# A change to a kernel

A Trainium2 kernel in Tile. Each change is traced through the code before it is run; then its result is given, and at the end why.

## The inputs

From the reference program:

~~~python
D_MODEL = 1024
BATCH = 1
SEQ = 1024
DEPTH = 2
GRID_W = 64
CTX_LEN = 256
N_EVEN = (DEPTH + 1) // 2
N_ODD = DEPTH // 2
DEEPNORM_ALPHA = (2 * DEPTH) ** 0.25
DEEPNORM_BETA = (8 * DEPTH) ** -0.25
LN_EPS = 1e-6
RMS_EPS = 1e-6
LRU_WIDTH = D_MODEL
LRU_HEADS = 16
LRU_HEAD_DIM = LRU_WIDTH // LRU_HEADS
CONV_W = 4
LRU_C = 8.0
FNET_GROUPS = 4
FNET_WIDTH = D_MODEL // 2
FNET_GROUP_DIM = FNET_WIDTH // FNET_GROUPS
MIX0_WIDTH = LRU_WIDTH + FNET_WIDTH
IN0_WIDTH = 2 * MIX0_WIDTH
MLA_HEADS = 16
Q_LORA = 256
KV_LORA = 128
QK_NOPE = 64
QK_ROPE = 32
V_DIM = 64
QK_DIM = QK_NOPE + QK_ROPE
MLA_WIDTH = MLA_HEADS * V_DIM
IN1_WIDTH = Q_LORA + KV_LORA + QK_ROPE + MLA_WIDTH
ROPE_PAIRS = QK_ROPE // 4
ROPE_THETA = 10000.0
ATTN_SCALE = QK_DIM ** -0.5
Q_BLOCK = 128
kernel_name = 'hybrid_rglru_fnet_mla_dit'
_drawn_inputs = setup_inputs
def setup_inputs(seed: int = 0) -> dict:
    key = jax.random.key(seed)
    keys = iter(jax.random.split(key, 40))
    def normal(shape, scale):
        return jax.random.normal(next(keys), shape, jnp.float32) * scale
    D = D_MODEL
    a0 = jax.random.uniform(next(keys), (N_EVEN, 2, LRU_WIDTH), jnp.float32, 0.9, 0.999)
    s = a0 ** (1.0 / LRU_C)
    lru_lambda = jnp.log(s) - jnp.log1p(-s)
    return {
        'x': normal((BATCH, SEQ, D), 1.0),
        'c': normal((BATCH, D), 1.0),
        'ctx': normal((BATCH, CTX_LEN, D), 1.0),
        'c_ctx': normal((D,), 1.0),
        'ada_w': normal((DEPTH, D, 3 * D), D ** -0.5),
        'ada_b': normal((DEPTH, 3 * D), 0.02),
        'ln_g': 1.0 + normal((DEPTH, D), 0.02),
        'ln_b': normal((DEPTH, D), 0.02),
        'w_in_rf': normal((N_EVEN, D, IN0_WIDTH), D ** -0.5),
        'conv_w': normal((N_EVEN, CONV_W, LRU_WIDTH), CONV_W ** -0.5),
        'conv_b': normal((N_EVEN, LRU_WIDTH), 0.02),
        'lru_gate_w': normal((N_EVEN, 2, 2, LRU_HEADS, LRU_HEAD_DIM, LRU_HEAD_DIM), LRU_HEAD_DIM ** -0.5),
        'lru_gate_b': normal((N_EVEN, 2, 2, LRU_WIDTH), 0.02),
        'lru_lambda': lru_lambda,
        'fnet_w': normal((N_EVEN, FNET_GROUPS, FNET_GROUP_DIM, FNET_GROUP_DIM), FNET_GROUP_DIM ** -0.5),
        'fnet_b': normal((N_EVEN, FNET_WIDTH), 0.02),
        'w_out_rf': normal((N_EVEN, MIX0_WIDTH, D), MIX0_WIDTH ** -0.5 * DEEPNORM_BETA),
        'w_in_mla': normal((N_ODD, D, IN1_WIDTH), D ** -0.5),
        'q_norm_g': 1.0 + normal((N_ODD, Q_LORA), 0.02),
        'kv_norm_g': 1.0 + normal((N_ODD, KV_LORA), 0.02),
        'w_uq': normal((N_ODD, Q_LORA, MLA_HEADS * QK_DIM), Q_LORA ** -0.5),
        'w_ukv': normal((N_ODD, KV_LORA, MLA_HEADS * (QK_NOPE + V_DIM)), KV_LORA ** -0.5),
        'w_out_mla': normal((N_ODD, MLA_WIDTH, D), MLA_WIDTH ** -0.5 * DEEPNORM_BETA),
    }
def setup_inputs(seed=0):
    import zlib
    import numpy as np
    out = dict(_drawn_inputs(seed))
    spreads = {}
    factors = {'lru_gate_b': 8.0, 'fnet_b': 8.0, 'q_norm_g': 8.0, 'kv_norm_g': 8.0}
    for name, (base, spread) in spreads.items():
        noise = np.random.default_rng([zlib.crc32(name.encode()), seed]).standard_normal(out[name].shape)
        drawn = base * np.exp(spread * noise) if base else spread * noise
        out[name] = jnp.asarray(drawn.astype(out[name].dtype))
    for name, factor in factors.items():
        out[name] = (out[name] * factor).astype(out[name].dtype)
    return out
~~~

## The kernel

This version passes the check below. Parts that the changes do not touch are left out, as marked.

~~~python
from contextlib import ExitStack
import numpy as np
import concourse.bass as bass
import concourse.tile as tile
from concourse import mybir
F32 = mybir.dt.float32
F32R = mybir.dt.float32r
AF = mybir.ActivationFunctionType
ALU = mybir.AluOpType
AX = mybir.AxisListType
PSUM = bass.MemoryType.PSUM
DRAM = bass.MemoryType.DRAM
P = 128
D = 1024
NC = 256
NL = 1024
T = NC + NL
KT = D // P
NT = T // P
H = 16
ALPHA = 4.0 ** 0.25
SCALE = 96.0 ** -0.5
LN_EPS = 1e-6
RMS_EPS = 1e-6
PB = 4
WA = 6
CH3 = ((0, 512), (512, 512), (1024, 256))
def _body(ctx, tc, ap, out, dbg=None):
    nc = tc.nc
    V, S, G, TE = nc.vector, nc.scalar, nc.gpsimd, nc.tensor
    dbg = dbg or {}
    def load(o, i):
        nc.sync.dma_start(out=o, in_=i)
    def f(x):
        return x.bitcast(F32)
    def pool(name, bufs=1, space=None, side=None):
        st = ExitStack()
        kw = {} if space is None else {"space": space}
        if side:
            kw["side"] = side
        p = st.enter_context(tc.tile_pool(name=name, bufs=bufs, reuse_waits="tile", **kw))
        return p, st.close
    def copy(eng, o, i):
        if eng is S:
            S.copy(out=o, in_=i)
        else:
            eng.tensor_copy(out=o, in_=i)
    def split(hi, lo, src, eh, el):
        copy(eh, hi, src)
        el.tensor_tensor(out=lo, in0=src, in1=f(hi), op=ALU.subtract)
    def mm3(o, lh, ll, rh, rl, start, stop):
        TE.matmul(o, lh, rh, start=start, stop=False)
        TE.matmul(o, lh, rl, start=False, stop=False)
        TE.matmul(o, ll, rh, start=False, stop=stop)
    const, const_c = pool("const")
    dram = ctx.enter_context(tc.tile_pool(name="dram", bufs=1, space=DRAM))
    ident = const.tile([P, P], F32, name="ident")
    load(ident, ap["ident"])
    vec = const.tile([P, ap["vec"].shape[1]], F32, name="vec")
# ... lines 60 to 65 left out
    def vv(n, i=0, w=1):
        return vec[:, off[n] + i : off[n] + i + w]
    lam = vv("lam", 0, 16)
    vpos = const.tile([P, 16], F32, name="vpos")
    vneg = const.tile([P, 16], F32, name="vneg")
    sp_p, sp_c = pool("sp")
    t0 = sp_p.tile([P, 16], F32, name="sp0")
    t1 = sp_p.tile([P, 16], F32, name="sp1")
    t2 = sp_p.tile([P, 16], F32, name="sp2")
    V.tensor_scalar(out=t0, in0=lam, scalar1=-1.0, scalar2=None, op0=ALU.mult)
    V.tensor_tensor(out=t1, in0=lam, in1=t0, op=ALU.min)
    S.activation(out=t1, in_=t1, func=AF.Exp)
    V.tensor_scalar(out=t2, in0=t1, scalar1=2.0, scalar2=None, op0=ALU.add)
    V.reciprocal(out=t2, in_=t2)
    V.tensor_tensor(out=t1, in0=t1, in1=t2, op=ALU.mult)
    V.tensor_tensor(out=t2, in0=t1, in1=t1, op=ALU.mult)
    NS = 8
    V.tensor_scalar(out=vneg, in0=t2, scalar1=2.0 / (2 * NS + 1), scalar2=2.0 / (2 * NS - 1), op0=ALU.mult, op1=ALU.add)
    for k in range(NS - 2, -1, -1):
        V.tensor_tensor(out=vneg, in0=vneg, in1=t2, op=ALU.mult)
        V.tensor_scalar(out=vneg, in0=vneg, scalar1=2.0 / (2 * k + 1), scalar2=None, op0=ALU.add)
    V.tensor_tensor(out=vneg, in0=vneg, in1=t1, op=ALU.mult)
    V.tensor_scalar(out=t0, in0=t0, scalar1=0.0, scalar2=None, op0=ALU.max)
    V.tensor_tensor(out=vpos, in0=vneg, in1=t0, op=ALU.add)
    V.tensor_scalar(out=vneg, in0=vpos, scalar1=-8.0, scalar2=None, op0=ALU.mult)
    V.tensor_scalar(out=vpos, in0=vpos, scalar1=8.0, scalar2=None, op0=ALU.mult)
    sp_c()
    cw = const.tile([P, 512], F32, name="cw")
    sw = const.tile([P, 512], F32, name="sw")
    z_ps, z_psc = pool("z_ps", 2, space=PSUM)
    g_ps, g_psc = pool("g_ps", 2, space=PSUM)
    def gtile(nm):
        return g_ps.tile([P, 512], F32, tag="g", name=nm)
    cond = const.tile([P, KT, 32], F32, name="cond")
    V.memset(cond, 0.0)
    cnd = const.tile([P, KT, 2], F32, name="cnd")
    load(cnd, ap["cond"])
    sgc = const.tile([P, KT, 2], F32, name="sgc")
    S.activation(out=sgc, in_=cnd, func=AF.Sigmoid)
    V.tensor_tensor(out=cond[:, :, 0:2], in0=cnd, in1=sgc, op=ALU.mult)
    mod = const.tile([P, 2, 2, 16], F32, name="mod")
    gate_dr = dram.tile([2, 2, D], F32, name="gate_dr")
    ut_p, ut_c = pool("ut", side="left")
    uh = [ut_p.tile([P, T], F32R, name=f"uh{k}") for k in range(KT)]
    ul = [ut_p.tile([P, T], F32R, name=f"ul{k}") for k in range(KT)]
    w_p, w_c = pool("w0", 2, side="left")
    ada_p, ada_c = pool("ada", side="right")
    def ada_mm(acc, w, kt, start, stop):
        for j in range(4):
            TE.matmul(acc[32 * j : 32 * j + 32, :], cond[:, kt, :], w[:, 512 * j : 512 * j + 512],
                      start=start, stop=stop, tile_position=(0, 32 * j))
    def ada_units(src, row, nm):
        us = []
        for kt in range(KT):
            def u(kt=kt):
                w = aw_p.tile([P, 2048], F32, tag="adaw", name=f"adaw{nm}{kt}")
                load(w, src[kt])
                acc = gtile(f"ada{nm}{kt}")
                ada_mm(acc, w, kt, True, True)
                if kt == 0:
                    V.tensor_copy(out=row, in_=acc)
                else:
                    V.tensor_tensor(out=row, in0=row, in1=acc, op=ALU.add)
            us.append(u)
        return us
    def ada_mod(l, row):
        tr = gtile(f"adatr{l}").rearrange("p (b c) -> p b c", b=4)
        for b in range(4):
            TE.transpose(tr[:, b, :], row[:, P * b : P * b + P], ident)
        bias = vv(f"adab{l}", 0, 16).rearrange("p (j b) -> p j b", b=4)
        for m in range(2):
            V.tensor_tensor(out=mod[:, l, m, :].rearrange("p (j b) -> p j b", b=4),
                            in0=tr.rearrange("p b (j r) -> p j b r", r=32)[:, :, :, m],
                            in1=bias, op=ALU.add)
        V.tensor_scalar(out=mod[:, l, :, 8:16], in0=mod[:, l, :, 8:16], scalar1=1.0, scalar2=None, op0=ALU.add)
    def ada_gate(row):
        gb = ada_p.tile([P, 512], F32, name="adagb")
        load(gb, ap["adab_g"])
        V.tensor_tensor(out=row, in0=row, in1=gb, op=ALU.add)
        for l in range(2):
            for hf in range(2):
                j = 2 * l + hf
                load(gate_dr[l][:, 512 * hf : 512 * hf + 512], row[32 * j : 32 * j + 2, :])
    a0_p, a0_c = pool("adaw0", 8, side="right")
    fw = a0_p.tile([P, 512], F32, bufs=1, name="fw")
    dft = [a0_p.tile([P, P], F32, bufs=1, name=n) for n in ("cosd", "sind")]
    def ada_part(h):
        acc = gtile(f"ada0{h}")
        for kt in range(KT):
            w = a0_p.tile([P, 512], F32, tag="adaw", name=f"adaw0{h}{kt}")
# ... lines 156 to 159 left out
        row = a0_p.tile([P, P], F32, tag="row", bufs=2, name=f"adarow0{h}")
        V.tensor_copy(out=row, in_=acc[:, 0:P])
        tr = gtile(f"adatr0{h}")
# ... lines 163 to 168 left out
        V.tensor_scalar(out=mod[:, 0, :, 8 + 2 * h : 10 + 2 * h], in0=mod[:, 0, :, 8 + 2 * h : 10 + 2 * h],
                        scalar1=1.0, scalar2=None, op0=ALU.add)
    xt_p, xt_c = pool("xt", 3, side="right")
    def u0(kt):
        x = xt_p.tile([P, T], F32, tag="xt", name=f"xt{kt}")
        load(x, ap["x_cm"][:, kt, :])
        for m, (a, b) in ((1, (0, NC)), (0, (NC, T))):
            V.tensor_scalar(out=x[:, a:b], in0=x[:, a:b], scalar1=mod[:, 0, m, 8 + kt : 9 + kt],
                            scalar2=mod[:, 0, m, kt : kt + 1], op0=ALU.mult, op1=ALU.add)
        split(uh[kt], ul[kt], x, S, V)
    def fold_dft():
        load(fw, ap["fw"])
        for d, n, o in zip(dft, ("cosd", "sind"), (cw, sw)):
            load(d, ap[n])
            ps = gtile(f"ps_{n}")
            TE.matmul(ps, d, fw, start=True, stop=True)
            S.copy(out=o, in_=ps)
    row1 = ada_p.tile([P, 512], F32, name="adarow1")
    rowg = ada_p.tile([P, 512], F32, name="adarowg")
    ada_work = ada_units(ap["ada_1"], row1, "m") + [lambda: ada_mod(1, row1)]
    ada_work += ada_units(ap["ada_g"], rowg, "g") + [lambda: ada_gate(rowg)]
    y_dr = dram.tile([12, P, T], F32, name="y_dr")
    def spread(work, n, i):
        return work[len(work) * i // n : len(work) * (i + 1) // n]
    def in0(m, work=()):
        wh, wl = ws.pop(m) if m in ws else w0_load(m)
        z = z_ps.tile([P, 1536], F32, tag="z", name=f"z{m}")
        for kt in range(KT):
            for wi, ui in ((wh, uh), (wh, ul), (wl, uh)):
                for a, n in CH3:
                    TE.matmul(z[:, a : a + n], wi[:, kt, :], ui[kt][:, a : a + n],
                              start=(kt == 0 and ui is uh and wi is wh),
                              stop=(kt == KT - 1 and wi is wl))
            for u in spread(work, KT, kt):
                u()
        return z
    def w0_load(m):
        w = w_p.tile([P, KT, P], F32, tag="w", name=f"w0_{m}")
        load(w, ap["w0"][m])
        wh = w_p.tile([P, KT, P], F32R, tag="wh", name=f"w0h_{m}")
        wl = w_p.tile([P, KT, P], F32R, tag="wl", name=f"w0l_{m}")
        split(wh, wl, w, V, G)
        return wh, wl
    ws = {}
    for h in range(4):
# ... lines 214 to 223 left out
    def silu_gate(m, p, work=()):
        z = in0(12 + m, work)
        sg = p.tile([P, T], F32, tag="sg", name=f"sg{m}")
        S.activation(out=sg, in_=z[:, :T], func=AF.Sigmoid)
        V.tensor_tensor(out=sg, in0=sg, in1=z[:, :T], op=ALU.mult)
        return sg
    def put(m, y):
        load(y_dr[m], y)
    lru, lru_c = pool("lru", side="right")
    def conv(j, work=()):
        z = in0(j, work)
        xc = lru.tile([P, T], F32, tag="xc", bufs=2, name=f"xc{j}")
        S.activation(out=xc, in_=z[:, :T], func=AF.Identity, scale=vv("convw", 4 * j + 1), bias=vv("convb", j))
        for k in (0, 2, 3):
            for s, e in ((0, NC), (NC, T)):
                lo, hi = max(s, s + 1 - k), min(e, e + 1 - k)
                V.scalar_tensor_tensor(out=xc[:, lo:hi], in0=z[:, lo + k - 1 : hi + k - 1],
                                       scalar=vv("convw", 4 * j + k), in1=xc[:, lo:hi], op0=ALU.mult, op1=ALU.add)
        gw = lru.tile([P, 4, P], F32, tag="gw", name=f"gw{j}")
        load(gw, ap["gw"][j])
        gh = lru.tile([P, 4, P], F32R, tag="gh", name=f"gh{j}")
        gl = lru.tile([P, 4, P], F32R, tag="gl", name=f"gl{j}")
        split(gh, gl, gw, V, G)
        xh = lru.tile([P, T], F32R, tag="xh", name=f"xh{j}")
        xl = lru.tile([P, T], F32R, tag="xl", name=f"xl{j}")
        split(xh, xl, xc, V, V)
        return xc, gh, gl, xh, xl
    def lt(nm):
        return lru.tile([P, T], F32, tag="lt", bufs=9, name=nm)
    def gate_units(j, c):
        xc, gh, gl, xh, xl = c
        gt = {}
        us = []
        for d in range(2):
            for g in range(2):
                for a, n in CH3:
                    def u(d=d, g=g, a=a, n=n):
                        if a == 0:
                            gt[d, g] = lt(f"gate{d}{g}_{j}")
                        ps = gtile(f"gps{j}{d}{g}{a}")
                        i = 2 * d + g
                        mm3(ps[:, :n], gh[:, i, :], gl[:, i, :], xh[:, a : a + n], xl[:, a : a + n], True, True)
                        S.activation(out=gt[d, g][:, a : a + n], in_=ps[:, :n], func=AF.Sigmoid, bias=vv("gateb", 4 * j + i))
                    us.append(u)
        return us, gt
    def lru_chain(j, xc, gt):
        hs = []
        th, aa = [], []
        for d in range(2):
            th.append(lt(f"th{d}_{j}"))
            S.activation(out=th[d], in_=gt[d, 0], func=AF.Tanh, scale=vpos[:, 8 * d + j : 8 * d + j + 1])
        for d in range(2):
            aa.append(lt(f"aa{d}_{j}"))
            S.activation(out=aa[d], in_=gt[d, 0], func=AF.Exp, scale=vneg[:, 8 * d + j : 8 * d + j + 1])
        for d in range(2):
            G.tensor_tensor(out=gt[d, 1], in0=gt[d, 1], in1=xc, op=ALU.mult)
        for d in range(2):
            S.activation(out=gt[d, 0], in_=aa[d], func=AF.Square)
            V.scalar_tensor_tensor(out=th[d], in0=gt[d, 0], scalar=1.0, in1=th[d], op0=ALU.add, op1=ALU.mult)
        for d in range(2):
            S.activation(out=th[d], in_=th[d], func=AF.Sqrt)
        for d in range(2):
            r, i, a, t = gt[d, 0], gt[d, 1], aa[d], th[d]
            V.tensor_tensor(out=i, in0=i, in1=t, op=ALU.mult)
            if d == 0:
                V.tensor_tensor_scan(out=r[:, 0:NC], data0=a[:, 0:NC], data1=i[:, 0:NC],
                                     initial=0.0, op0=ALU.mult, op1=ALU.add)
                V.tensor_tensor_scan(out=r[:, NC:T], data0=a[:, NC:T], data1=i[:, NC:T],
                                     initial=r[:, NC - 1 : NC], op0=ALU.mult, op1=ALU.add)
            else:
                c = slice(NC - 1, None, -1)
                l = slice(T - 1, NC - 1, -1)
                V.tensor_tensor_scan(out=r[:, c], data0=a[:, c], data1=i[:, c],
                                     initial=0.0, op0=ALU.mult, op1=ALU.add)
                V.tensor_tensor_scan(out=r[:, l], data0=a[:, l], data1=i[:, l],
                                     initial=r[:, 0:1], op0=ALU.mult, op1=ALU.add)
            hs.append(r)
        G.tensor_tensor(out=hs[0], in0=hs[0], in1=hs[1], op=ALU.add)
        if "hs" in dbg:
            load(dbg["hs"][j], hs[0])
        return hs[0]
    cv = conv(0)
    for j in range(8):
        us, gt = gate_units(j, cv)
        aw1 = spread(ada_work, 8, j)
        nxt = None
        if j + 1 < 8:
            nxt = conv(j + 1, us[:8] + aw1[:1] + us[8:])
            us = []
        if j + 1 < 8:
            h = lru_chain(j, cv[0], gt)
            sg = silu_gate(j, lru, aw1[1:])
        else:
            sg = silu_gate(j, lru, us + aw1)
            h = lru_chain(j, cv[0], gt)
        V.tensor_tensor(out=sg, in0=sg, in1=h, op=ALU.mult)
        put(j, sg)
        cv = nxt
    lru_c()
    aw_c()
# ... lines 324 to 326 left out
    fus = [ft_p.tile([P, T], F32, name=f"fu{i}") for i in range(2)]
    evs = ft_p.tile([P, 640], F32, name="ev")
    ods = ft_p.tile([P, 640], F32, name="od")
    fold = ft_p.tile([P, 4, 256], F32, name="fold")
    tabs = {}
    for n in ("cos_h", "cos_l", "sin_h", "sin_l"):
        t = ft_p.tile([P, 2, 2, 256], F32R, name=n)
        G.dma_start(out=t, in_=ap[n])
        tabs[n] = t
    tc_c = ft_p.tile([P, P], F32, name="cos_c")
    load(tc_c, ap["cos_c"])
    tc_s = ft_p.tile([P, P], F32, name="sin_c")
    load(tc_s, ap["sin_c"])
    alt = ft_p.tile([P, 256 + P], F32, name="alt")
    load(alt, ap["alt"])
    NLH, NCH = NL // 2, NC // 2
    def fourier(g, work=()):
        z = in0(8 + g, work)
        u, ev, od = fus[g % 2], evs, ods
        S.copy(out=u, in_=z[:, :T])
# ... lines 347 to 352 left out
        V.tensor_copy(out=ev[:, 0:1], in_=u[:, 0:1])
# ... lines 354 to 357 left out
        V.tensor_tensor(out=fold[:, 0, 0:1], in0=u[:, NC : NC + 1], in1=u[:, NC + NLH : NC + NLH + 1], op=ALU.add)
        V.tensor_tensor(out=fold[:, 1, 0:1], in0=u[:, NC : NC + 1], in1=u[:, NC + NLH : NC + NLH + 1], op=ALU.subtract)
        V.memset(fold[:, 2:4, 0:1], 0.0)
        mid = ft_p.tile([P, 4], F32, tag="mid", name=f"mid{g}")
        V.tensor_copy(out=mid[:, 0:1], in_=u[:, NCH : NCH + 1])
        V.tensor_copy(out=mid[:, 2:3], in_=ev[:, NCH + 256 : NCH + 257])
        for q, (s, n) in enumerate(((0, NC), (NC, NL))):
            pr = ft_p.tile([P, 2], F32, tag=f"pr{q}", name=f"pr{g}{q}")
# ... lines 366 to 368 left out
        fo = fo_p.tile([P, T], F32, tag=f"fo{g}", name=f"fo{g}")
        al = ft_p.tile([P, 256 + P], F32, tag="al", name=f"al{g}")
        oo = ft_p.tile([P, 256], F32, tag="oo", name=f"oo{g}")
        mo = ft_p.tile([P, 5], F32, tag="mo", name=f"mo{g}")
        cc = ft_p.tile([P, 2 * P], F32, tag="cc", name=f"cc{g}")
        hl = {}
        def channel(n, f0, wt):
            def run():
                aps = gtile(f"aps{g}{n}")
                for i in range(4):
                    TE.matmul(aps[:, P * i : P * i + P], fold[:, f0 + i // 2, P * (i % 2) : P * (i % 2) + P], wt, start=True, stop=True)
                hi = ft_p.tile([P, 512], F32R, tag=f"{n}h", name=f"{n}h{g}")
                lo = ft_p.tile([P, 512], F32R, tag=f"{n}l", name=f"{n}l{g}")
                split(hi, lo, aps, S, V)
                hl[n] = (hi, lo)
            return run
        def small():
            cps = gtile(f"cps{g}")
            TE.matmul(cps[:, 0:P], ev[:, 0:NCH], cg, start=True, stop=True)
            TE.matmul(cps[:, P : 2 * P], od[:, 0:NCH], sgm, start=True, stop=True)
            TE.matmul(cps[:, 2 * P : 2 * P + 4], cg, mid, start=True, stop=True)
            TE.matmul(cps[:, 2 * P + 4 : 2 * P + 5], sgm, od[:, NCH + 256 : NCH + 257], start=True, stop=True)
            V.tensor_copy(out=cc, in_=cps[:, 0 : 2 * P])
            V.tensor_copy(out=mo, in_=cps[:, 2 * P : 2 * P + 5])
            V.tensor_scalar(out=al[:, 0:256], in0=alt[:, 0:256], scalar1=mo[:, 2:3], scalar2=vv("fnetb", g), op0=ALU.mult, op1=ALU.add)
            V.tensor_scalar(out=al[:, 256:], in0=alt[:, 256:], scalar1=mo[:, 0:1], scalar2=vv("fnetb", g), op0=ALU.mult, op1=ALU.add)
            V.tensor_scalar(out=fo[:, NCH : NCH + 1], in0=mo[:, 1:2], scalar1=(NC * P) ** -0.5, scalar2=vv("fnetb", g), op0=ALU.mult, op1=ALU.add)
            V.tensor_scalar(out=fo[:, NC + NLH : NC + NLH + 1], in0=mo[:, 3:4], scalar1=(NL * P) ** -0.5, scalar2=vv("fnetb", g), op0=ALU.mult, op1=ALU.add)
        def ctx_out():
            pc = gtile(f"pc{g}")
            TE.matmul(pc[:, 0:P], cc[:, 0:P], tc_c, start=True, stop=True)
            TE.matmul(pc[:, P : 2 * P], cc[:, P : 2 * P], tc_s, start=True, stop=True)
            V.tensor_tensor(out=al[:, 256:], in0=al[:, 256:], in1=pc[:, 0:P], op=ALU.add)
            V.tensor_tensor(out=fo[:, 0:NCH], in0=al[:, 256:], in1=pc[:, P : 2 * P], op=ALU.subtract)
            V.tensor_tensor(out=fo[:, NC - 1 : NCH : -1], in0=al[:, 257:], in1=pc[:, P + 1 : 2 * P], op=ALU.add)
        def seq(n, tn, nm):
            o = gtile(f"{nm}{g}")
            hi, lo = hl[n]
            for e in range(2):
                for i in range(2):
                    c = slice(256 * e + P * i, 256 * e + P * i + P)
                    mm3(o[:, 256 * e : 256 * e + 256], hi[:, c], lo[:, c],
                        tabs[tn + "_h"][:, e, i, :], tabs[tn + "_l"][:, e, i, :], i == 0, i == 1)
            return o
        pes = {}
        def even():
            pes[0] = seq("a", "cos", "pe")
            V.tensor_tensor(out=al[:, 0:256], in0=al[:, 0:256], in1=pes[0][:, 0:256], op=ALU.add)
        def odd():
            pe, po = pes[0], seq("b", "sin", "po")
            V.tensor_tensor(out=fo[:, NC : NC + NLH : 2], in0=al[:, 0:256], in1=po[:, 0:256], op=ALU.subtract)
            V.tensor_tensor(out=fo[:, T - 2 : NC + NLH : -2], in0=al[:, 1:256], in1=po[:, 1:256], op=ALU.add)
            V.scalar_tensor_tensor(out=oo, in0=alt[:, 0:256], scalar=mo[:, 4:5], in1=po[:, 256:512], op0=ALU.mult, op1=ALU.add)
            V.scalar_tensor_tensor(out=fo[:, NC + 1 : NC + NLH : 2], in0=pe[:, 256:512], scalar=vv("fnetb", g), in1=oo,
                                   op0=ALU.add, op1=ALU.subtract)
            V.scalar_tensor_tensor(out=fo[:, T - 1 : NC + NLH : -2], in0=pe[:, 256:512], scalar=vv("fnetb", g), in1=oo,
                                   op0=ALU.add, op1=ALU.add)
            if "f" in dbg:
                load(dbg["f"][g], fo)
        nop = lambda: None
# ... lines 429 to 435 left out
    for g in range(4):
        sg = silu_gate(8 + g, fo_p, work)
        if g == 0:
            ft_c()
            wo_p, wo_c = pool("wo", 2, side="right")
            woh = [wo_p.tile([P, D], F32R, bufs=1, name=f"woh{k}") for k in range(WA)]
            wol = [wo_p.tile([P, D], F32R, bufs=1, name=f"wol{k}") for k in range(WA)]
            work = []
        V.tensor_tensor(out=sg, in0=sg, in1=fos[g], op=ALU.mult)
        (G if g > 1 else nc.sync).dma_start(out=y_dr[8 + g], in_=sg)
        def wo_load(k):
            r = w_p.tile([P, D], F32, tag="w", name=f"woraw{k}")
            load(r, ap["wo0"][:, k, :])
            split(woh[k], wol[k], r, S, V)
# ... lines 450 to 453 left out
    def y_load(t, p):
        yr = p.tile([P, 8, P], F32, tag="w" if p is w_p else "yr", name=f"yra{t}")
        load(yr, y_dr[0:8].rearrange("k p t -> p k t")[:, :, P * t : P * t + P])
        yh = wo_p.tile([P, 8, P], F32R, tag="yh", name=f"yha{t}")
        yl = wo_p.tile([P, 8, P], F32R, tag="yl", name=f"yla{t}")
        split(yh, yl, yr, S, G)
        ya[t] = (yh, yl)
# ... lines 461 to 468 left out
    nn = [n_p.tile([P, D], F32, name=f"n{t}") for t in range(NT)]
    raw_p, raw_c = pool("raw", 2, side="left")
    for k in range(WA, 12):
        r = raw_p.tile([P, D], F32, tag="raw", name=f"woraw{k}")
        load(r, ap["wo0"][:, k, :])
        woh.append(raw_p.tile([P, D], F32R, bufs=1, name=f"woh{k}"))
        wol.append(raw_p.tile([P, D], F32R, bufs=1, name=f"wol{k}"))
        split(woh[k], wol[k], r, S, V)
    gbc = [raw_p.tile([P, D], F32, bufs=1, name=f"gbc{m}") for m in range(2)]
    epsl = const.tile([P, 1], F32, name="epsl")
    V.memset(epsl, LN_EPS)
    y_ps, y_psc = pool("y_ps", 2, space=PSUM)
    n_dr = dram.tile([8, P, D], F32, name="n_dr")
    def layer_norm(h, o, p, nm):
        st = p.tile([P, 2, 6], F32, tag="st", name=f"st{nm}")
        for i in range(2):
            V.bn_stats(out=st[:, i, :], in_=h[:, 512 * i : 512 * i + 512])
        mv = p.tile([P, 2], F32, tag="mv", name=f"mv{nm}")
        V.bn_aggr(out=mv, in_=st.rearrange("p a b -> p (a b)"))
        rs = p.tile([P, 1], F32, tag="rs", name=f"rs{nm}")
        S.activation(out=rs, in_=mv[:, 1:2], func=AF.Sqrt, bias=epsl)
        V.reciprocal(out=rs, in_=rs)
        V.tensor_scalar(out=o, in0=h, scalar1=mv[:, 0:1], scalar2=rs, op0=ALU.subtract, op1=ALU.mult)
    for t in range(NT):
# ... lines 493 to 495 left out
        yr = raw_p.tile([P, 4, P], F32, tag="yrb", bufs=1, name=f"yrb{t}")
        load(yr, y_dr[8:12].rearrange("k p t -> p k t")[:, :, P * t : P * t + P])
        yh = raw_p.tile([P, 4, P], F32R, tag="yh", name=f"yhb{t}")
        yl = raw_p.tile([P, 4, P], F32R, tag="yl", name=f"ylb{t}")
        split(yh, yl, yr, S, G)
        yhs, yls = ya.pop(t)
        yh = [yhs[:, k, :] for k in range(8)] + [yh[:, k, :] for k in range(4)]
# ... lines 503 to 506 left out
        x = raw_p.tile([P, D], F32, tag="xr", name=f"xr{t}")
        load(x, ap["x_tm"][t])
        ps = y_ps.tile([P, D], F32, tag="y", name=f"y{t}")
        for k in range(12):
            for a, b in ((yh, woh), (yh, wol), (yl, woh)):
                for hf in range(2):
                    TE.matmul(ps[:, 512 * hf : 512 * hf + 512], a[k], b[k][:, 512 * hf : 512 * hf + 512],
                              start=(k == 0 and a is yh and b is woh), stop=(k == 11 and a is yl))
        h = raw_p.tile([P, D], F32, tag="h", bufs=1, name=f"h{t}")
        V.tensor_tensor(out=h, in0=gbc[m], in1=ps, op=ALU.mult)
        V.scalar_tensor_tensor(out=h, in0=x, scalar=ALPHA, in1=h, op0=ALU.mult, op1=ALU.add)
# ... lines 518 to 523 left out
    f1 = const.tile([P, 2, 2, 8], F32, name="f1")
    for m in range(2):
        V.tensor_tensor(out=f1[:, m, 0, :], in0=vv("lng", 0, 8), in1=mod[:, 1, m, 8:16], op=ALU.mult)
        V.tensor_tensor(out=f1[:, m, 1, :], in0=vv("lnb", 0, 8), in1=mod[:, 1, m, 8:16], op=ALU.mult)
        V.tensor_tensor(out=f1[:, m, 1, :], in0=f1[:, m, 1, :], in1=mod[:, 1, m, 0:8], op=ALU.add)
    sg_dr = dram.tile([8, P, NL], F32, name="sg_dr")
    o_dr = dram.tile([8, P, NL], F32, name="o_dr")
    lat_p, lat_c = pool("lat", side="right")
    qnh = [lat_p.tile([P, NL], F32R, name=f"qnh{k}") for k in range(2)]
    qnl = [lat_p.tile([P, NL], F32R, name=f"qnl{k}") for k in range(2)]
    kvh = lat_p.tile([P, T], F32R, name="kvh")
    kvl = lat_p.tile([P, T], F32R, name="kvl")
    u1_p, u1_c = pool("u1", side="right")
    kr_t = u1_p.tile([96, T], F32, name="kr_t")
    u1h = [u1_p.tile([P, NL], F32R, name=f"u1h{k}") for k in range(KT)]
    u1l = [u1_p.tile([P, NL], F32R, name=f"u1l{k}") for k in range(KT)]
    ub_p, ub_c = pool("ub", 4, side="right")
    def ub(nm):
        return ub_p.tile([P, 1024], F32R, tag="ub", name=nm)
    uchs = [ub(f"uch{i}").rearrange("p (k t) -> p k t", k=4) for i in range(2)]
    ucls = [ub(f"ucl{i}").rearrange("p (k t) -> p k t", k=4) for i in range(2)]
    uch = [uchs[k // 4][:, k % 4, :] for k in range(KT)]
    ucl = [ucls[k // 4][:, k % 4, :] for k in range(KT)]
    wgs = {}
    def wg_load(m, el):
        w = ub_p.tile([P, KT, P], F32, tag="wg", bufs=1, name=f"wg{m}")
        load(w, ap["w1g"][m])
        wh = ub(f"wgh{m}").rearrange("p (k c) -> p k c", k=KT)
        wl = ub(f"wgl{m}").rearrange("p (k c) -> p k c", k=KT)
        split(wh, wl, w, V, el)
        wgs[m] = (wh, wl)
    e_p, e_c = pool("e", 2, side="right")
    w1h = e_p.tile([P, KT, 416], F32R, bufs=1, name="w1h")
    w1l = e_p.tile([P, KT, 416], F32R, bufs=1, name="w1l")
    for k in range(KT):
        w1 = e_p.tile([P, 416], F32, tag="w1", bufs=4, name=f"w1_{k}")
        load(w1, ap["w1s"][:, k, :])
        split(w1h[:, k, :], w1l[:, k, :], w1, S if k % 2 else V, V if k % 2 else G)
    rope_c = e_p.tile([P, 8, 32], F32, bufs=1, name="rope_c")
    rope_s = e_p.tile([P, 8, 32], F32, bufs=1, name="rope_s")
    load(rope_c, ap["ropec_tm"])
    load(rope_s, ap["ropes_tm"])
    e_ps, e_psc = pool("e_ps", 2, space=PSUM)
    epsr = const.tile([P, 1], F32, name="epsr")
    V.memset(epsr, RMS_EPS)
    def u1_group(t0, nt):
        m = 1 if t0 < 2 else 0
        for k in range(KT):
            ps = e_ps.tile([P, 512], F32, tag="tr", bufs=3, name=f"tr{t0}{k}")
            n = P * nt
            for i in range(nt):
                TE.transpose(ps[:, P * i : P * i + P], nn[t0 + i][:, P * k : P * k + P], ident)
            tmp = e_p.tile([P, 512], F32, tag="u1f", bufs=3, name=f"u1f{t0}{k}")
            S.activation(out=tmp[:, :n], in_=ps[:, :n], func=AF.Identity,
                         scale=f1[:, m, 0, k : k + 1], bias=f1[:, m, 1, k : k + 1])
            if m:
                split(uch[k], ucl[k], tmp[:, :n], V, G)
            else:
                c = slice(P * (t0 - 2), P * (t0 - 2) + n)
                split(u1h[k][:, c], u1l[k][:, c], tmp[:, :n], V, G if k % 2 else V)
    qks = {}
    def in1(t):
        ps = e_ps.tile([P, 512], F32, tag="in1", name=f"in1_{t}")
        c0 = 0 if t >= 2 else 256 - 32
        for k in range(KT):
            if t < 2:
                a, b, tk = uch[k], ucl[k], slice(P * t, P * t + P)
            else:
                a, b, tk = u1h[k], u1l[k], slice(P * (t - 2), P * (t - 2) + P)
            mm3(ps[:, c0:416], a[:, tk], b[:, tk], w1h[:, k, c0:], w1l[:, k, c0:], k == 0, k == KT - 1)
        qk = e_p.tile([P, 416], F32, tag="qk", name=f"qk{t}")
        st = e_p.tile([P, 2, 6], F32, tag="st", name=f"rst{t}")
        mv = e_p.tile([P, 2, 2], F32, tag="mv", name=f"rmv{t}")
        rs = e_p.tile([P, 2], F32, tag="rs", name=f"rrs{t}")
        parts = ((0, 0, 256), (1, 256, 384)) if t >= 2 else ((1, 256, 384),)
        for i, a, b in parts:
            V.bn_stats(out=st[:, i, :], in_=ps[:, a:b])
            V.bn_aggr(out=mv[:, i, :], in_=st[:, i, :])
            V.scalar_tensor_tensor(out=rs[:, i : i + 1], in0=mv[:, i, 0:1], scalar=mv[:, i, 0:1], in1=mv[:, i, 1:2],
                                   op0=ALU.mult, op1=ALU.add)
        i0 = parts[0][0]
        S.activation(out=rs[:, i0:2], in_=rs[:, i0:2], func=AF.Sqrt, bias=epsr)
        V.reciprocal(out=rs[:, i0:2], in_=rs[:, i0:2])
        for i, a, b in parts:
            V.tensor_scalar(out=qk[:, a:b], in0=ps[:, a:b], scalar1=rs[:, i : i + 1], scalar2=None, op0=ALU.mult)
        if t < 2:
            V.tensor_copy(out=qk[:, 384:416], in_=ps[:, 384:416])
        else:
            kr = e_p.tile([P, 32], F32, tag="kr", name=f"kr{t}")
            V.tensor_copy(out=kr, in_=ps[:, 384:416])
            t1 = e_p.tile([P, 32], F32, tag="krt", name=f"krt{t}")
            k4 = kr.rearrange("p (a h r) -> p a h r", a=2, h=2)
            t4 = t1.rearrange("p (a h r) -> p a h r", a=2, h=2)
            s4 = rope_s[:, t - 2, :].rearrange("p (a h r) -> p a h r", a=2, h=2)
            for hf in range(2):
                G.tensor_tensor(out=t4[:, :, hf, :], in0=k4[:, :, 1 - hf, :], in1=s4[:, :, hf, :], op=ALU.mult)
            G.tensor_tensor(out=kr, in0=kr, in1=rope_c[:, t - 2, :], op=ALU.mult)
            G.tensor_tensor(out=qk[:, 384:416], in0=kr, in1=t1, op=ALU.add)
        qks[t] = qk
    def trq(t):
        qk = qks.pop(t)
        pt = e_ps.tile([P, 512], F32, tag="trq", name=f"trq{t}")
        tk = slice(P * t, P * t + P)
        if t >= 2:
            tl = slice(P * (t - 2), P * (t - 2) + P)
            for i in range(2):
                TE.transpose(pt[:, P * i : P * i + P], qk[:, P * i : P * i + P], ident)
        TE.transpose(pt[:, 256:384], qk[:, 256:384], ident)
        TE.transpose(pt[0:96, 384:512], qk[:, 320:416], ident)
        if t >= 2:
            for i in range(2):
                split(qnh[i][:, tl], qnl[i][:, tl], pt[:, P * i : P * i + P], S, V)
        split(kvh[:, tk], kvl[:, tk], pt[:, 256:384], S, V)
        S.copy(out=kr_t[64:96, tk], in_=pt[64:96, 384:512])
    u1_group(0, 2)
    u1_group(2, 4)
    for t in range(NT):
        if t == 4:
            u1_group(6, 4)
        if t == 6:
            wg_load(0, G)
# ... lines 645 to 650 left out
    e_psc()
    s_ps, s_psc = pool("s_ps", 4, space=PSUM)
    m_ps, m_psc = pool("m_ps", 2, space=PSUM)
    Qh, Ql, Kh, Kl = {}, {}, {}, {}
    def slots(p, i0):
        for i in (i0, i0 + 1):
            Qh[i] = p.tile([97, NL], F32R, name=f"Qh{i}")
            Ql[i] = p.tile([96, NL], F32R, name=f"Ql{i}")
            Kh[i] = p.tile([97, T], F32R, name=f"Kh{i}")
            Kl[i] = p.tile([96, T], F32R, name=f"Kl{i}")
            if i == 0:
                for t in range(NT):
                    G.tensor_copy(out=Kh[0][96:97, P * t : P * t + P], in_=one)
                S.copy(out=Kh[0][64:96, :], in_=kr_t[64:96, :])
                V.tensor_tensor(out=Kl[0][64:96, :], in0=kr_t[64:96, :], in1=f(Kh[0])[64:96, :], op=ALU.subtract)
            else:
                e = G if i == 1 else V
                e.tensor_copy(out=Kh[i][64:97, :], in_=f(Kh[0])[64:97, :])
                e.tensor_copy(out=Kl[i][64:96, :], in_=f(Kl[0])[64:96, :])
    pr_p, pr_c = pool("prep", side="left")
    one = pr_p.tile([1, P], F32, name="one")
    V.memset(one, 1.0)
    vt = {0: pr_p.tile([P, NT, 256], F32, name="v_even")}
# ... lines 674 to 676 left out
    def prep_quad(q):
        w = pr_p.tile([P, 2, 3, P], F32, tag="wq", name=f"wq{q}")
        load(w, ap["wq"][q])
        wh = pr_p.tile([P, 2, 3, P], F32R, tag="wqh", name=f"wqh{q}")
        wl = pr_p.tile([P, 2, 3, P], F32R, tag="wql", name=f"wql{q}")
        u = pr_p.tile([P, 512], F32, tag="wk", name=f"wk{q}")
        load(u, ap["wkv"][q])
        kh = pr_p.tile([P, 512], F32R, tag="wkh", name=f"wkh{q}")
        kl = pr_p.tile([P, 512], F32R, tag="wkl", name=f"wkl{q}")
        roth = pr_p.tile([P, NL], F32R, tag="roth", name=f"roth{q}")
        rotl = pr_p.tile([P, NL], F32R, tag="rotl", name=f"rotl{q}")
        quad[q] = [wh, wl, kh, kl, roth, rotl, None]
        def weights():
            for k in range(2):
                V.tensor_scalar(out=w[:, k, :, :], in0=w[:, k, :, :], scalar1=vv("qng", k), scalar2=None, op0=ALU.mult)
            split(wh, wl, w, V, G)
            V.tensor_scalar(out=u, in0=u, scalar1=vv("kvng"), scalar2=None, op0=ALU.mult)
            split(kh, kl, u, V, G)
        st = {}
        def ra(hf):
            def run():
                c = slice(512 * hf, 512 * hf + 512)
                pa = m_ps.tile([P, 512], F32, tag="m", name=f"pra{q}{hf}")
                for k in range(2):
                    mm3(pa, wh[:, k, 2, :], wl[:, k, 2, :], qnh[k][:, c], qnl[k][:, c], k == 0, k == 1)
                rc = pr_p.tile([P, 512], F32, tag="rc", name=f"rc{q}{hf}")
                load(rc, ap["ropec_cm"][:, c])
                rs = pr_p.tile([P, 512], F32, tag="rs", name=f"rs{q}{hf}")
                load(rs, ap["ropes_cm"][:, c])
                st[hf] = pr_p.tile([P, 512], F32, tag="rot", name=f"rot{q}{hf}")
# ... lines 707 to 713 left out
    def prep_v(q):
        kh, kl = quad[q][2:4]
        def run(t):
            def r():
                quad[q][6] = vt[q % 2]
                pv = m_ps.tile([P, 512], F32, tag="m", name=f"pv{q}{t}")
                for i in range(2):
                    c = slice(P * (t + i), P * (t + i) + P)
                    mm3(pv[:, 256 * i : 256 * i + 256], kvh[:, c], kvl[:, c], kh[:, 256:512], kl[:, 256:512], True, True)
                S.copy(out=quad[q][6][:, t : t + 2, :].rearrange("p a b -> p (a b)"), in_=pv)
            return r
        return [(run(t), 0.8) for t in range(0, NT, 2)]
    def prep_pair(p):
        q, i = divmod(p, 2)
        wh, wl, kh, kl, roth, rotl, v = quad[q]
        sl = [2 * (p % 2), 2 * (p % 2) + 1]
        def qn(hf):
            def run():
                c = slice(512 * hf, 512 * hf + 512)
                pq = m_ps.tile([P, 512], F32, tag="m", name=f"pq{p}{hf}")
                for k in range(2):
                    mm3(pq, wh[:, k, i, :], wl[:, k, i, :], qnh[k][:, c], qnl[k][:, c], k == 0, k == 1)
                for a in range(2):
                    split(Qh[sl[a]][0:64, c], Ql[sl[a]][0:64, c], pq[64 * a : 64 * a + 64, :], S, V)
            return run
        def qr():
            for a in range(2):
                g = slice(64 * i + 32 * a, 64 * i + 32 * a + 32)
                V.tensor_copy(out=Qh[sl[a]][64:96, :], in_=f(roth)[g, :])
                V.tensor_copy(out=Ql[sl[a]][64:96, :], in_=f(rotl)[g, :])
        def kn(a0, n):
            def run():
                pk = m_ps.tile([P, 512], F32, tag="m", name=f"pk{p}{a0}")
                mm3(pk[:, :n], kh[:, P * i : P * i + P], kl[:, P * i : P * i + P], kvh[:, a0 : a0 + n], kvl[:, a0 : a0 + n], True, True)
                for a in range(2):
                    split(Kh[sl[a]][0:64, a0 : a0 + n], Kl[sl[a]][0:64, a0 : a0 + n], pk[64 * a : 64 * a + 64, :n], S, V)
            return run
        return [(kn(a0, n), 1.3) for a0, n in CH3] + [(qn(0), 1.5), (qr, 2.2), (qn(1), 1.5)]
    def max_pass(p):
        nm = pr_p.tile([P, 2, 8], F32, tag="nm", bufs=2, name=f"nm{p}")
        def unit(a, t):
            def run():
                s = 2 * (p % 2) + a
                m3 = pr_p.tile([P, 3], F32, tag="m3", bufs=3, name=f"m3{p}{a}{t}")
                for i, (a0, n) in enumerate(CH3):
                    ps = m_ps.tile([P, 512], F32, tag="m", name=f"mx{p}{a}{t}{i}")
                    TE.matmul(ps[:, :n], Qh[s][0:96, P * t : P * t + P], Kh[s][0:96, a0 : a0 + n], start=True, stop=True)
                    V.tensor_reduce(out=m3[:, i : i + 1], in_=ps[:, :n], axis=AX.X, op=ALU.max)
                V.tensor_reduce(out=nm[:, a, t : t + 1], in_=m3, axis=AX.X, op=ALU.max)
            return run
        def rows():
            pt = m_ps.tile([P, 512], F32, tag="m", name=f"mt{p}")
            TE.transpose(pt[0:16, 0:P], nm.rearrange("p a t -> p (a t)"), ident)
            row = pr_p.tile([16, P], F32R, tag="mrow", name=f"mrow{p}")
            V.tensor_scalar(out=row, in0=pt[0:16, 0:P], scalar1=-1.0, scalar2=None, op0=ALU.mult)
            for a in range(2):
                s = 2 * (p % 2) + a
                G.dma_start(out=Qh[s][96:97, :], in_=row[8 * a : 8 * a + 8, :])
        return [(unit(a, t), 2.0) for t in range(8) for a in range(2)] + [(rows, 0.5)]
    wait = [(lambda: None, 0.0)] * 4
    work = prep_quad(0)
    work = work[:1] + wait + work[1:] + prep_pair(0) + max_pass(0) + prep_v(0)
    step = 0
    for m in range(8):
        if m + 1 < 8:
            wg_load(m + 1, G)
        wh, wl = wgs.pop(m)
        for q in range(2):
            ps = s_ps.tile([P, 512], F32, tag="s", name=f"in1g{m}{q}")
            c = slice(512 * q, 512 * q + 512)
            for k in range(KT):
                mm3(ps, wh[:, k, :], wl[:, k, :], u1h[k][:, c], u1l[k][:, c], k == 0, k == KT - 1)
                for u, _ in spread(work, 128, step):
                    u()
                step += 1
            sg = eg_p.tile([P, 512], F32, tag="sg1", name=f"sg1_{m}{q}")
            S.activation(out=sg, in_=ps, func=AF.Sigmoid)
            V.tensor_tensor(out=sg, in0=sg, in1=ps, op=ALU.mult)
            load(sg_dr[m][:, c], sg)
    eg_c()
    ub_c()
    u1_c()
    at, at_c = pool("at", side="right")
    o_ps, o_psc = pool("o_ps", 1, space=PSUM)
    slots(at, 2)
    ones = at.tile([P, 64], F32, name="ones")
    V.memset(ones, 1.0)
    def attend(p, hf, kt, st):
# ... lines 802 to 804 left out
        if kt == 0:
            st["sg"] = at.tile([P, 512], F32, tag="sgt", bufs=2, name=f"sgt{p}{hf}")
            load(st["sg"], sg_dr[p][:, c])
            st["o"] = o_ps.tile([P, 512], F32, tag="o", name=f"po{p}{hf}")
            st["ra"] = [at.tile([P, 512], F32, tag=f"ra{a}", bufs=2, name=f"ra{p}{hf}{a}") for a in range(2)]
            st["e"] = []
        es = []
        for a in range(2):
            s = 2 * (p % 2) + a
            ps = s_ps.tile([P, 512], F32, tag="s", name=f"s{p}{hf}{kt}{a}")
# ... lines 815 to 817 left out
            e = at.tile([P, 512], F32, tag=f"p{a}", bufs=PB, name=f"p{p}{hf}{kt}{a}")
            S.activation(out=e, in_=ps, func=AF.Exp, scale=SCALE)
            es.append(e)
            if kt:
                ra = st["ra"][a]
                G.tensor_tensor(out=ra, in0=st["e"][0][a] if kt == 1 else ra, in1=e, op=ALU.add)
        st["e"].append(es)
        def pv(k):
            for a in range(2):
                TE.matmul(st["o"][64 * a : 64 * a + 64, :], quad[q][6][:, k, 128 * i + 64 * a : 128 * i + 64 * a + 64],
                          st["e"][k][a], start=(k == 0), stop=(k == NT - 1), tile_position=(0, 64 * a))
        if kt:
            pv(kt - 1)
        if kt == NT - 1:
            pv(kt)
            st["osb"] = at.tile([P, 512], F32, tag="osb", bufs=2, name=f"osb{p}{hf}")
            S.copy(out=st["osb"], in_=st["o"])
    def finish(p, hf, st):
        c = slice(512 * hf, 512 * hf + 512)
        def rows():
            st["rp"] = o_ps.tile([P, 512], F32, tag="r", name=f"rp{p}{hf}")
            for a in range(2):
                TE.matmul(st["rp"][64 * a : 64 * a + 64, :], ones, st["ra"][a], start=True, stop=True, tile_position=(0, 64 * a))
            st["ri"] = at.tile([P, 512], F32, tag="ri", name=f"ri{p}{hf}")
            V.tensor_tensor(out=st["sg"], in0=st["sg"], in1=st["osb"], op=ALU.mult)
        def piece(b):
            def run():
                d = slice(P * b, P * b + P)
                V.reciprocal(out=st["ri"][:, d], in_=st["rp"][:, d])
            return run
        def last():
            V.tensor_tensor(out=st["sg"], in0=st["ri"], in1=st["sg"], op=ALU.mult)
            load(o_dr[p][:, c], st["sg"])
        return [rows] + [piece(b) for b in range(4)] + [last]
    vt[1] = at.tile([P, NT, 256], F32, name="v_odd")
    tail = []
    for p in range(8):
# ... lines 855 to 867 left out
        else:
            pr_c()
            f1_p, f1_c = pool("fin1", 2, side="left")
            w1o = [f1_p.tile([P, D], F32R, bufs=1, name=f"w1oh{k}") for k in range(8)]
            w1p = [f1_p.tile([P, D], F32R, bufs=1, name=f"w1ol{k}") for k in range(8)]
            g1 = at.tile([P, D], F32, name="g1bc")
            def wo1_load(k):
                def run():
                    if k == 0:
                        load(g1, gate_dr[1][0:1, :].to_broadcast([P, D]))
                    r = f1_p.tile([P, D], F32, tag="raw", name=f"w1oraw{k}")
                    load(r, ap["wo1"][:, k, :])
                    V.tensor_tensor(out=r, in0=r, in1=g1, op=ALU.mult)
                    split(w1o[k], w1p[k], r, V, V)
                return run
            for k in range(8):
# ... lines 884 to 886 left out
        for hf in range(2):
# ... lines 888 to 903 left out
    ln1 = fp.tile([P, 2, D], F32, bufs=1, name="ln1")
    ln0 = fp.tile([P, 2, D], F32, bufs=1, name="ln0")
    f_ps, f_psc = pool("f_ps", 3, space=PSUM)
    for t in range(8):
        orw = f1_p.tile([P, 8, P], F32, tag="raw", name=f"orw{t}")
        load(orw, o_dr.rearrange("k p t -> p k t")[:, :, P * t : P * t + P])
        op = f1_p if t == 0 else fp
        oh = op.tile([P, 8, P], F32R, tag="oh", bufs=1 if t == 0 else 2, name=f"oh{t}")
        ol = op.tile([P, 8, P], F32R, tag="ol", bufs=1 if t == 0 else 2, name=f"ol{t}")
        split(oh, ol, orw, S, V)
        x = fp.tile([P, D], F32, tag="hres", name=f"hres{t}")
# ... lines 915 to 917 left out
        G.tensor_tensor(out=x, in0=x, in1=ln0[:, 0, :], op=ALU.mult)
        G.tensor_tensor(out=x, in0=x, in1=ln0[:, 1, :], op=ALU.add)
        if t == 0:
            load(ln1, ap["lnw1"].to_broadcast([P, 2, D]))
        ps = f_ps.tile([P, D], F32, tag="y", name=f"yf{t}")
        h = fp.tile([P, D], F32, tag="h", name=f"hf{t}")
        st = fp.tile([P, 2, 6], F32, tag="st", name=f"stb{t}")
# ... lines 925 to 934 left out
        mv = fp.tile([P, 2], F32, tag="mv", name=f"mvb{t}")
        V.bn_aggr(out=mv, in_=st.rearrange("p a b -> p (a b)"))
        rs = fp.tile([P, 1], F32, tag="rs", name=f"rsb{t}")
        S.activation(out=rs, in_=mv[:, 1:2], func=AF.Sqrt, bias=epsl)
        V.reciprocal(out=rs, in_=rs)
        for hf in range(2):
# ... lines 941 to 949 left out
VEC = (("lam", 16), ("adab0", 16), ("adab1", 16), ("convw", 32), ("convb", 8), ("gateb", 32), ("fnetb", 4),
       ("lng", 8), ("lnb", 8), ("qng", 2), ("kvng", 1))
def _round12(x):
    b = np.ascontiguousarray(x, np.float32).view(np.uint32).astype(np.uint64)
    b = (b + 0x7FF + ((b >> 12) & 1)) & 0xFFFFF000
    return b.astype(np.uint32).view(np.float32)
def _constants():
# ... lines 957 to 960 left out
    def seq(n):
        i = np.arange(n // 2)
        ph = 2 * np.pi * ((i[:, None] * i[None, :]) % n) / n
        s = (n * P) ** -0.5
        return np.cos(ph) * s, np.sin(ph) * s
# ... lines 966 to 973 left out
    c["alt"] = np.tile(alt.astype(np.float32), (P, 1))
# ... lines 975 to 982 left out
    c["ropec_cm"] = np.ascontiguousarray(np.tile(rc.T, (4, 1)))
    c["ropes_cm"] = np.ascontiguousarray(np.tile(rs.T, (4, 1)))
# ... lines 985 to 988 left out
    def cm(v):
        return np.asarray(v).reshape(-1, P).T
# ... lines 991 to 1034 left out
def kernel(**inputs):
# ... lines 1036 to 1040 left out
    for n, v in arrays.items():
        feed[f"in_{n}"] = v
        aps[n] = nc.dram_tensor(f"in_{n}", v.shape, mybir.dt.from_np(v.dtype), kind="ExternalInput").ap()
    out = nc.dram_tensor("out_0", (1, NL, D), F32, kind="ExternalOutput").ap()
# ... lines 1045 to 1049 left out
~~~

## The check

Each version is built for the chip and then run in the instruction-level simulator with its race detector on. The run must end, and the outputs must be finite and agree with the reference within bounds. A version can fail by a data race, a semaphore race, a deadlock, NaN or inf, wrong values, a read of memory that it has not written, or a refusal by the build. The simulator fills memory that was never written with NaN and refuses most reads of bytes that still belong to an earlier tile. Tile gives a tile its slot at its first write; tiles of one tag take their slots in the order in which the code first writes them, while other ready work may be reordered; a deadlock over slots is found when the kernel is built. The race detector takes semaphore waits and drains, with what follows from them, as order. Queue order serves between TensorE's matmuls and transposes, except in the row-tile case below; on another engine it does not order a compute instruction's write after an earlier compute instruction's read, whatever the distance. It also counts as data races, when nothing orders them, two engines on one PSUM bank and 32-partition quadrant, reads included; two matmuls from different row tiles of one tiling mode into one bank and quadrant; and two Pool instructions in which different Q7 cores both read or both write the same 16 partitions, the cores being counted from each operand's start partition. A wait on an engine's compute instruction covers its earlier compute instructions. Most reads of SBUF or PSUM bytes last written under another tensor's name are refused, padding included.

## Change 1, to the kernel above

~~~diff
--- before.py
+++ after.py
@@ -24,6 +24,8 @@
 RMS_EPS = 1e-6
 PB = 4
 WA = 6
+MB = 3
+SB = 4
 CH3 = ((0, 512), (512, 512), (1024, 256))
 def _body(ctx, tc, ap, out, dbg=None):
     nc = tc.nc
@@ -221,9 +223,10 @@
     xt_c()
     a0_c()
     aw_p, aw_c = pool("adaw", 1, side="right")
+    lru = None
     def silu_gate(m, p, work=()):
         z = in0(12 + m, work)
-        sg = p.tile([P, T], F32, tag="sg", name=f"sg{m}")
+        sg = p.tile([P, T], F32, tag="sg", bufs=2 if p is lru else 1, name=f"sg{m}")
         S.activation(out=sg, in_=z[:, :T], func=AF.Sigmoid)
         V.tensor_tensor(out=sg, in0=sg, in1=z[:, :T], op=ALU.mult)
         return sg
@@ -302,19 +305,20 @@
         if "hs" in dbg:
             load(dbg["hs"][j], hs[0])
         return hs[0]
+    aw1 = spread(ada_work, 8, 0)
     cv = conv(0)
+    sg0 = silu_gate(0, lru, aw1[1:])
+    nop = lambda: None
     for j in range(8):
         us, gt = gate_units(j, cv)
-        aw1 = spread(ada_work, 8, j)
-        nxt = None
-        if j + 1 < 8:
-            nxt = conv(j + 1, us[:8] + aw1[:1] + us[8:])
-            us = []
-        if j + 1 < 8:
+        a1 = spread(ada_work, 8, j) if j else aw1[:1]
+        if j < 7:
+            pad = [nop] * 8 if j == 1 else []
+            nxt = conv(j + 1, pad + us[:8] + a1[:1] + us[8:])
             h = lru_chain(j, cv[0], gt)
-            sg = silu_gate(j, lru, aw1[1:])
+            sg = silu_gate(j, lru, a1[1:]) if j else sg0
         else:
-            sg = silu_gate(j, lru, us + aw1)
+            sg = silu_gate(j, lru, us + a1)
             h = lru_chain(j, cv[0], gt)
         V.tensor_tensor(out=sg, in0=sg, in1=h, op=ALU.mult)
         put(j, sg)
@@ -545,12 +549,12 @@
     uch = [uchs[k // 4][:, k % 4, :] for k in range(KT)]
     ucl = [ucls[k // 4][:, k % 4, :] for k in range(KT)]
     wgs = {}
-    def wg_load(m, el):
+    def wg_load(m, eh, el):
         w = ub_p.tile([P, KT, P], F32, tag="wg", bufs=1, name=f"wg{m}")
         load(w, ap["w1g"][m])
         wh = ub(f"wgh{m}").rearrange("p (k c) -> p k c", k=KT)
         wl = ub(f"wgl{m}").rearrange("p (k c) -> p k c", k=KT)
-        split(wh, wl, w, V, el)
+        split(wh, wl, w, eh, el)
         wgs[m] = (wh, wl)
     e_p, e_c = pool("e", 2, side="right")
     w1h = e_p.tile([P, KT, 416], F32R, bufs=1, name="w1h")
@@ -564,12 +568,13 @@
     load(rope_c, ap["ropec_tm"])
     load(rope_s, ap["ropes_tm"])
     e_ps, e_psc = pool("e_ps", 2, space=PSUM)
+    t_ps, t_psc = pool("t_ps", 4, space=PSUM)
     epsr = const.tile([P, 1], F32, name="epsr")
     V.memset(epsr, RMS_EPS)
     def u1_group(t0, nt):
         m = 1 if t0 < 2 else 0
         for k in range(KT):
-            ps = e_ps.tile([P, 512], F32, tag="tr", bufs=3, name=f"tr{t0}{k}")
+            ps = t_ps.tile([P, 512], F32, tag="tr", name=f"tr{t0}{k}")
             n = P * nt
             for i in range(nt):
                 TE.transpose(ps[:, P * i : P * i + P], nn[t0 + i][:, P * k : P * k + P], ident)
@@ -577,7 +582,7 @@
             S.activation(out=tmp[:, :n], in_=ps[:, :n], func=AF.Identity,
                          scale=f1[:, m, 0, k : k + 1], bias=f1[:, m, 1, k : k + 1])
             if m:
-                split(uch[k], ucl[k], tmp[:, :n], V, G)
+                split(uch[k], ucl[k], tmp[:, :n], V, V)
             else:
                 c = slice(P * (t0 - 2), P * (t0 - 2) + n)
                 split(u1h[k][:, c], u1l[k][:, c], tmp[:, :n], V, G if k % 2 else V)
@@ -641,16 +646,17 @@
         if t == 4:
             u1_group(6, 4)
         if t == 6:
-            wg_load(0, G)
+            wg_load(0, G, G)
         in1(t)
         if t:
             trq(t - 1)
     trq(NT - 1)
     e_c()
     n_c()
+    t_psc()
     e_psc()
-    s_ps, s_psc = pool("s_ps", 4, space=PSUM)
-    m_ps, m_psc = pool("m_ps", 2, space=PSUM)
+    s_ps, s_psc = pool("s_ps", SB, space=PSUM)
+    m_ps, m_psc = pool("m_ps", MB, space=PSUM)
     Qh, Ql, Kh, Kl = {}, {}, {}, {}
     def slots(p, i0):
         for i in (i0, i0 + 1):
@@ -776,7 +782,7 @@
     step = 0
     for m in range(8):
         if m + 1 < 8:
-            wg_load(m + 1, G)
+            wg_load(m + 1, G if m == 0 else S, G)
         wh, wl = wgs.pop(m)
         for q in range(2):
             ps = s_ps.tile([P, 512], F32, tag="s", name=f"in1g{m}{q}")
@@ -835,7 +841,7 @@
     def finish(p, hf, st):
         c = slice(512 * hf, 512 * hf + 512)
         def rows():
-            st["rp"] = o_ps.tile([P, 512], F32, tag="r", name=f"rp{p}{hf}")
+            st["rp"] = m_ps.tile([P, 512], F32, tag="m", name=f"rp{p}{hf}")
             for a in range(2):
                 TE.matmul(st["rp"][64 * a : 64 * a + 64, :], ones, st["ra"][a], start=True, stop=True, tile_position=(0, 64 * a))
             st["ri"] = at.tile([P, 512], F32, tag="ri", name=f"ri{p}{hf}")
~~~

### Trace

1. The hunks, in order.
   - Constants `MB = 3` and `SB = 4` are added.
   - `lru = None` is set before `silu_gate`, and tag `sg` gets `bufs=2 if p is lru else 1`.
   - The loop over `j` is rebuilt: `aw1`, `sg0` and `nop` come before it, `a1` replaces `aw1` inside it, and `pad` is added at j = 1. This touches the order of the `ada_work` units, `row1`, `z`, `w`/`wh`/`wl`, `sg`, and PSUM tag `g`.
   - `wg_load(m, eh, el)` lets the caller choose the engine of the hi copy.
   - A PSUM pool `t_ps` with 4 slots takes tag `tr` out of `e_ps`, where it had 3.
   - The context `split` in `u1_group` moves from V, G to V, V.
   - `wg_load(0, G, G)`, `t_psc()`, `SB` and `MB` appear at the phase change, and the later `wg_load` uses G or S for the hi copy.
   - `rp` moves from `o_ps` tag `r` to `m_ps` tag `m`.

2. `lru = None` and `p is lru`. Does the nested function see None? `lru` is a local of `_body`, rebound by `lru, lru_c = pool("lru", side="right")` before the first `silu_gate` call. The closure reads the current binding, so calls with `lru` get 2 slots and calls with `fo_p` get 1. The name lookup is sound.

3. Space for the second `sg` slot (5120 bytes per partition). In bytes:
   - `const`, printed tiles only: ident 512, vec 143 columns padded to 576, vpos and vneg 128, cw and sw 4096, cond 1024, cnd and sgc 128, mod 256, and small later tiles about 192, in all 6912.
   - `ut`: 16 × 5120 = 81920.
   - `w0`: 2 × 3 × 4096 = 24576.
   - `ada`: 3 × 2048 = 6144. `adaw`: 8192.
   - `lru`: xc 10240, gw/gh/gl 6144, xh/xl 10240, lt 9 × 5120 = 46080, sg 10240, in all 82944.

   The total is 210688. The Trainium skill's SBUF page gives about 208 KiB usable, which is 212992. About 2304 bytes remain, so the printed tiles fit. Lines 60 to 65 and 214 to 223 are left out and could hold more.

4. The unit list. `ada_units(..., row1, "m")` yields 8 units, then the `ada_mod` unit, then 8 for `rowg`, then `ada_gate`: 18 in all. `spread(ada_work, 8, 0)` is the slice 0:2, which is the units kt = 0 and kt = 1 for `row1`. Slice j = 1 is 2:4, j = 2 is 4:6, j = 3 is 6:9, and the last, j = 7, is 15:18.

5. The old order at j = 0. `conv(1, us[:8] + aw1[:1] + us[8:])` ran kt = 0, and `silu_gate(0, lru, aw1[1:])` ran kt = 1 afterwards. Unit kt = 0 does `V.tensor_copy(out=row, in_=acc)`. Unit kt = 1 does `V.tensor_tensor(out=row, in0=row, in1=acc, op=ALU.add)`. The first wrote what the second read.

6. The new order at j = 0.
   - `cv = conv(0)` carries no work.
   - `sg0 = silu_gate(0, lru, aw1[1:])` then runs before the loop. It calls `in0(12, work)` with one unit; `spread(work, KT, kt)` with length 1 and KT = 8 gives the slice 0:1 at kt = 7, so unit kt = 1 is emitted there.
   - Only then does the loop at j = 0 take `a1 = aw1[:1]` and run kt = 0 inside `conv(1, ...)`.

   The accumulating unit now precedes the initialising one.

7. Is `row1` written anywhere before that? It is made by `row1 = ada_p.tile([P, 512], F32, name="adarow1")`, with no memset after it in the printed lines. Units take their weights from `aw_p`, which is bound by `aw_p, aw_c = pool("adaw", 1, side="right")`, the last of the left-out lines 214 to 223, so no unit of this list can have run there. `ada_part` writes its own `row` from `a0_p`. A scheduler cannot swap kt = 0 ahead: both units access `row1`, and Tile's dependencies follow the traced order, with kt = 0's copy a later write than kt = 1's read. So the first access to `row1` is the read `in0=row` in kt = 1, and that same add is its first write. The bytes hold either the never-written fill or an earlier tile's data.

8. What follows if that read were let through? At j = 0 the kt = 0 copy overwrites all 512 columns of `row1`, dropping the kt = 1 product, and kt = 2 to 7 add onto it. NaN in `row1` would be erased before `ada_mod(1, row1)`, leaving layer 1's modulation short of one eighth of its contraction. The values would then be wrong, but the read comes first.

9. The rest of the loop. For j = 1, `pad` is 8 nops, then 8 gate units, one ada unit and 4 gate units: 21 items spread over 8 trips, indices in order. For j = 7, `us + a1` goes to `silu_gate`, as before. For `sg`, sg0 is live until `put(0, sg)`, and sg1 takes the second slot; two slots suffice. `z` has two slots: conv(0) and silu 0 take them, and conv(1) waits for the reads of z0, which need nothing from it. No slot cycle appears.

10. PSUM during the `e` phase: `in1` 2 and `trq` 2, plus `t_ps` 4, make 8 banks against 7 before. The earlier sum of 7 left at most one bank to any other pool, while `g_ps` takes 2, `y_ps` 4 and `z_ps` 6, so none of them was open. Eight fit. The closes `t_psc()` and then `e_psc()` are in reverse order of opening.

11. The attention phase. `s_ps` 4, `m_ps` 3 and `o_ps` with only tag `o`, 1, make 8. `rp` in tag `m` is held from `rows` until the fourth `piece`; other `m` tiles can rotate in the remaining two slots. The two matmuls into `rp` use column positions (0, 0) and (0, 64), one row tile and different quadrants, so no collision arises. The close of `m_ps` lies in left-out lines.

12. `wg_load` with G or S for the copy and G for the subtract uses SBUF operands only, legal for both engines. Tile places the wait between the hi copy and the read `f(hi)`, and both Pool operands start at partition 0, so each core reads what it wrote. The V, V split is likewise plain.

13. Weighing. The forecast fault is the read of `row1` by unit kt = 1 ahead of any write, certain on every schedule and early in the kernel. Lost values downstream come later. The build could conceivably object to a tile read before its first write, or the fill could be reported as NaN on the way, but the cause is an unwritten read. The printed space and slot counts give no earlier failure.

Verdict before the run: it reads memory that it has not written, or goes out of bounds (chance of passing: 3 in 100).

### Result

The version read memory that it had not written, or went out of bounds.

~~~text
RuntimeError: Attempt to read data for sbuf tensor adarow1_151 (id: 38) accessed memory that's uninitialized
~~~

## Trying a fix

Steps 6 and 7 found this: `adarow1` in the message is `row1`, read by the kt = 1 unit inside `sg0`. A repair can emit kt = 0 first; exchanging the slices `aw1[1:]` and `aw1[:1]` does so and keeps the early `sg0`.

~~~diff
--- before.py
+++ after.py
@@ -308,9 +308,9 @@
     aw1 = spread(ada_work, 8, 0)
     cv = conv(0)
-    sg0 = silu_gate(0, lru, aw1[1:])
+    sg0 = silu_gate(0, lru, aw1[:1])
     nop = lambda: None
     for j in range(8):
         us, gt = gate_units(j, cv)
-        a1 = spread(ada_work, 8, j) if j else aw1[:1]
+        a1 = spread(ada_work, 8, j) if j else aw1[1:]
         if j < 7:
             pad = [nop] * 8 if j == 1 else []
~~~

`aw1` holds two units, so each still runs once: kt = 0 copies into `row1` in `sg0`, kt = 1 adds to it in `conv(1, ...)`, and kt = 2 follows at j = 1. No tile, slot or byte is added. The remaining risk lies in what the early stop in the simulator hid, such as the hi copies moved to Pool. These show no fault in the printed lines. Chance of passing: 88 in 100.

The patched version passed the check.

The run confirms that with kt = 0 in `sg0` and kt = 1 in the loop the whole kernel passes; it was not run on a chip. The patch cures the fault, since `row1` is again written before it is read and every unit still runs once. It gives up nothing of the change: the early `sg0`, the buffers and the engine choices stay. No hunk was tested alone, and the printed code shows no other place to mend.

## Why change 1 failed

The rule is that the instruction that initialises an accumulator must be emitted before any that adds to it. Tile's dependencies follow emission order, so no schedule restores an order that the code has reversed. The order comes from the code; the refusal of the unwritten read comes from the message.

The original loop used the same two slices safely, because `conv(j + 1, us[:8] + aw1[:1] + us[8:])` preceded `silu_gate(j, lru, aw1[1:])`.

A chip would be harmed too (not run): the late copy overwrites kt = 1's product, and `ada_mod(1, row1)` uses a sum lacking one of its eight parts, by the code alone.

The trace in hindsight. Step 6 decided it, by finding that `sg0` emits kt = 1 ahead of kt = 0; step 7 confirmed that no printed line writes `row1` earlier. Recounted and holding: 18 units, slices 0:2, 6:9 and 15:18, and 21 items at j = 1. Step 3's margin rested on left-out lines, as did the close of `m_ps` in step 11; the patched version keeps the same buffers and passes, which settles both for the build and the simulator. Step 13's doubt, whether NaN or a build objection would come instead, is settled by the message. Step 8's lost product cannot occur in the patched version, where the copy comes first.

To carry over. When a change hoists a call that carries part of a work list, list the units in their new emission order and check that the one that initialises an accumulator still precedes every unit that adds to it.
